# A change to a kernel

A Trainium2 kernel in raw Bass. Each change is traced through the code before it is run; then its result is given, and at the end why.

## The inputs

From the reference program:

~~~python
D_MODEL = 1024
BATCH = 1
SEQ = 128
DEPTH = 1
DEC_BATCH = 1
DEC_SEQ = 512
PAST_LEN = 128
GRID_W = 64
MIX_W = D_MODEL
LRU_W = MIX_W // 2
LRU_BLOCKS = 8
LRU_BS = LRU_W // LRU_BLOCKS
LRU_CONV = 4
LRU_PAD_L = 2
LRU_PAD_R = 1
RGLRU_C = 8.0
GLA_W = MIX_W - LRU_W
GLA_HEADS = 4
GLA_DV = GLA_W // GLA_HEADS
GLA_DK = GLA_DV // 2
GLA_QK = GLA_HEADS * GLA_DK
GLA_RANK = 16
GLA_TAU = 16.0
GLA_CHUNK = 64
N_GROUPS = 4
EXP_PER_GROUP = 4
N_EXPERTS = N_GROUPS * EXP_PER_GROUP
TOP_K_IN_GROUP = 2
D_EXPERT = 256
EPS = 1e-6
IN_SIZES = (LRU_W, LRU_W, GLA_QK, GLA_QK, GLA_W, GLA_W, 2 * GLA_RANK)
IN_SPLITS = tuple(int(s) for s in np.cumsum(IN_SIZES)[:-1])
IN_COLS = int(sum(IN_SIZES))
kernel_name = "hybrid_lru_gla_hmoe_diffusion_step"
~~~

The reference program's inputs, by name, type and shape:

~~~text
x_prompt: float32 [1, 128, 1024]
x_sample: float32 [1, 512, 1024]
state_lru: float32 [1, 1, 2, 512]
state_gla: float32 [1, 1, 2, 4, 64, 128]
c: float32 [1, 1024]
c_ctx: float32 [1024]
ada_w: float32 [1, 1024, 6144]
ada_b: float32 [1, 6144]
norm1_g: float32 [1, 1024]
w_in: float32 [1, 1024, 2592]
conv_w: float32 [1, 4, 512]
conv_b: float32 [1, 512]
lru_wr: float32 [1, 2, 8, 64, 64]
lru_br: float32 [1, 2, 512]
lru_wi: float32 [1, 2, 8, 64, 64]
lru_bi: float32 [1, 2, 512]
lru_lam: float32 [1, 2, 512]
gla_wg: float32 [1, 2, 16, 256]
gla_bg: float32 [1, 2, 256]
gla_norm_g: float32 [1, 128]
w_out: float32 [1, 1024, 1024]
norm2_g: float32 [1, 1024]
router_gw: float32 [1, 1024, 4]
router_gb: float32 [1, 4]
router_ew: float32 [1, 1024, 16]
router_eb: float32 [1, 16]
exp_w13: float32 [1, 16, 1024, 512]
exp_w2: float32 [1, 16, 256, 1024]
final_g: float32 [1024]
~~~

## The kernel

This version passes the check below. Parts that the changes do not touch are left out, as marked.

~~~python
from contextlib import ExitStack
import concourse.bass as bass
from concourse import mybir
F32 = mybir.dt.float32
I32 = mybir.dt.int32
U32 = mybir.dt.uint32
ALU = mybir.AluOpType
ACT = mybir.ActivationFunctionType
AX = mybir.AxisListType
P = 128
EPS = 1e-6
GRID_W = 64
CHUNK = 64
RGLRU_C = 8.0
GLA_TAU = 16.0
def hybrid_step(nc, x_prompt, x_sample, state_lru, state_gla, c, c_ctx, ada_w, ada_b, norm1_g, w_in,
# ... lines 17 to 19 left out
    D = x_sample.shape[2]
# ... lines 21 to 24 left out
    NT = N // P
# ... lines 26 to 36 left out
    NE = router_ew.shape[2]
# ... lines 38 to 52 left out
    with ctx:
        def sb(name, shape, dt=F32):
            return ctx.enter_context(nc.sbuf_tensor(name, shape, dt))
        def sem(name):
            return ctx.enter_context(nc.semaphore(name))
# ... lines 58 to 91 left out
        S = tmp[:, o0:o0 + 4 * NST * DV].rearrange("p (g c v) -> p g c v", g=4, c=NST)
# ... lines 93 to 100 left out
        rows = [[tmp[:, 0:D], tmp[:, D:2 * D], tmp[:, 4 * N:4 * N + D], tmp[:, 4 * N + D:4 * N + 2 * D]],
                [tmp[:, 10 * N:10 * N + D], tmp[:, 10 * N + D:10 * N + 2 * D], qk[:, 0:D], qk[:, D:2 * D]]]
        o0 = 14 * N
        h2 = tmp[:, o0:o0 + 2 * D].rearrange("p (b d) -> p b d", b=2)
# ... lines 105 to 138 left out
        zero = sb("zero", [P, P])
        ident = sb("ident", [P, P])
        ones = sb("ones", [P, P])
        before = sb("before", [P, P])
# ... lines 143 to 168 left out
        r16 = scratch_of(3, NT * NE).rearrange("p a (t e) -> p a t e", t=NT)
        csum = scratch_of(NT, NE)
        tok_sel = scratch_of(2, NT * NE)
        th_scr = csum.rearrange("p a b -> p (a b)")[:, 0:NE * (NT - 1)].rearrange("p (a b) -> p a b", a=NE)
# ... lines 173 to 177 left out
        tok_sum = scratch_of(1, NE)[:, 0, :]
# ... lines 179 to 181 left out
        rt = sb("rt", [P, 8, NT])
        xb = rt[:, :, :].rearrange("p a t -> p (a t)")[:, 0:2 * LC].rearrange("p (c s) -> p c s", c=LC)
# ... lines 184 to 200 left out
        ms = ctx.enter_context(nc.psum_tensor("ms", [P, 2, 512], F32))
# ... lines 202 to 270 left out
        took = {"A": sem("act_took"), "D": sem("dve_took")}
        sums = sem("sums")
        roots = sem("roots")
        act_chain = sem("act_chain")
        dve_chain = sem("dve_chain")
# ... lines 276 to 286 left out
        bready = sem("bready")
        diffs = sem("diffs")
        exps = sem("exps")
        qk_ready = sem("qk_ready")
        kd_ready = sem("kd_ready")
        qin_ready = sem("qin_ready")
        sg_in = sem("sg_in")
        att_ready = sem("att_ready")
        oroot = sem("oroot")
        rowsT = sem("rowsT")
        rows_t_out = sem("rows_t_out")
        rows_out = sem("rows_out")
        rows_in = [sem(f"rows_in{i}") for i in range(2)]
        mx_half = sem("mx_half")
        x1_half = sem("x1_half")
        turned_half = sem("turned_half")
        rows_half = sem("rows_half")
        router_ready = sem("router_ready")
# ... lines 305 to 310 stand in the diff
        xr_in = [sem(f"xr_in{i}") for i in range(3)]
        back_out = [sem(f"back_out{i}") for i in range(3)]
        z_half = sem("z_half")
        z_sum = sem("z_sum")
        z_root = sem("z_root")
        normed = sem("normed")
        rows_done = [sem(f"rows_done{i}") for i in range(2)]
        lfin_ready = sem("lfin_ready")
        lfinT = sem("lfinT")
        lfin_t_out = sem("lfin_t_out")
        outs = sem("outs")
        logits_ready = sem("logits_ready")
        gexp = sem("gexp")
        gready = sem("gready")
        eexp = sem("eexp")
        eready = sem("eready")
        choice = sem("choice")
        ranks = sem("ranks")
        placed = sem("placed")
        tables = sem("tables")
        gates_placed = sem("gates_placed")
        gate_table = sem("gate_table")
        routed = sem("routed")
# ... lines 334 to 384 left out
        def _(sp):
# ... lines 386 to 414 left out
            for wn, src in enumerate((lru_wr, lru_wi)):
                for s in range(2):
                    blocks = src[0, s].rearrange("(c h) a b -> h a c b", h=2)
                    for half in range(2):
                        sp.dma_start(lruw[half * LB:(half + 1) * LB, wn, s, :, half * LB:(half + 1) * LB],
                                     blocks[half]).then_inc(lruw_in, 16)
# ... lines 421 to 447 left out
            def load_row(seq, kind):
                i = 4 * seq + kind
                sp.dma_start(rows[seq][kind], rows_d[i * D:(i + 1) * D].rearrange("(a n) -> a n", a=1).to_broadcast([P, D])) \
# ... lines 451 to 453 left out
                load_row(0, kind)
            for s in range(2):
                for t in range(QT):
                    sp.dma_start(state_gla_new[0, 0, s, 2 * t:2 * t + 2].rearrange("h k v -> (h k) v"), sfin[:, 2 * t + s, :]) \
                        .then_inc(outs, 16)
            wait_taken(sp, f"oT{NT - 1}")
            for kind in range(4):
                load_row(1, kind)
            sp.wait_ge(lfin_t_out, 1)
            sp.dma_start(state_lru_new[0, 0].rearrange("s (c n) -> (s c) n", n=P), lfin_t[:, :]).then_inc(outs, 16)
            def load13(u):
                w = exp_w13[0, order_of[u]].rearrange("(k p) f -> p k f", p=P)
                sp.dma_start(e13[u % 4], w).then_inc(e13_in[u % 4], 16)
            def load2(u):
                w = exp_w2[0, order_of[u]].rearrange("(k p) f -> p k f", p=P)
                sp.dma_start(e2[u % 4], w).then_inc(e2_in[u % 4], 16)
            load13(0)
# ... lines 471 to 477 stand in the diff
            wait_taken(sp, "mx4")
            sp.wait_ge(gx_in[0], 16)
            load2(1)
            load13(2)
            load2(2)
            sp.wait_ge(logits_ready, NT)
            for i in range(2):
# ... lines 485 to 491 stand in the diff
                load13(u)
                sp.wait_ge(y_done, 2 * (u - 3))
                load2(u)
            sp.wait_ge(moe_done, 1)
            n_over = sp.value_load(eidi[0:1, NOV:NOV + 1], min_val=0, max_val=NOV)
            with sp.If(n_over > 0):
                with sp.Fori(0, NOV) as i:
                    with sp.If(n_over > i):
                        e = sp.value_load(eidi[0:1, bass.ds(i, 1)], min_val=0, max_val=NE - 1)
                        sp.dma_start(e13[0], exp_w13[0, bass.ds(e, 1)].rearrange("a (k p) f -> p (a k) f", p=P)).then_inc(ov["w"], 16)
                        sp.dma_start(e2[0], exp_w2[0, bass.ds(e, 1)].rearrange("a (k p) f -> p (a k) f", p=P)).then_inc(ov["w"], 16)
                        sp.wait_ge(ov["out"], (i + 1) * 48)
                        sp.sem_inc(ov_turns, 1)
                    sp.nop()
            sp.wait_ge(outs, 16 * (4 + 1))
        @block.gpsimd
        def _(pool):
            n_chain = [0]
            def link(ins):
                n_chain[0] += 1
                ins.then_inc(pool_chain, 1)
                pool.wait_ge(pool_chain, n_chain[0])
# ... lines 514 to 519 left out
            nc.gpsimd.memset(zero[:, :], 0.0)
            nc.gpsimd.memset(wgb[:, :], 0.0)
            link(nc.gpsimd.memset(ones[:, :], 1.0))
# ... lines 523 to 527 left out
            nc.gpsimd.affine_select(out=before[:, :], in_=ones[:, :], compare_op=ALU.is_gt, fill=0.0, base=0,
                                    pattern=[[1, P]], channel_multiplier=-1)
            nc.gpsimd.affine_select(out=mask[:, 0, :], in_=ones[:, :], compare_op=ALU.is_ge, fill=0.0, base=0,
                                    pattern=[[1, P]], channel_multiplier=-1)
            link(nc.gpsimd.affine_select(out=mask[:, 1, :], in_=ones[:, :], compare_op=ALU.is_ge, fill=0.0, base=0,
# ... lines 533 to 546 left out
            for g in range(4):
                r = 3 * (g % 2)
                last = CHUNK - 1 if g % 2 == 0 else 0
                pool.wait_ge(exps, g + 1)
                nc.gpsimd.tensor_tensor(gt[:, r + 2, :], gt[:, r + 2, :], kk[:, g // 2, :], ALU.mult).then_inc(kd_ready, 1)
                link(nc.gpsimd.tensor_copy(dec[:, g, :], qin[:, g, :].rearrange("p (c i) -> p c i", i=CHUNK)[:, :, last]))
# ... lines 553 to 566 left out
                if u >= 3 + NG:
                    pool.wait_ge(normed, u - 3 - NG + 1)
                pool.indirect_dma_start(xr[:, u % 3, :], None, xacc_d[:, :], rows_at(slot_tok[:, e:e + 1]),
                                        bounds_check=N - 1, oob_is_err=False).then_inc(xr_in[u % 3], 16)
            def put_back(u):
                e = order_of[u]
                pool.wait_ge(z_half, 2 * u + 2)
                pool.indirect_dma_start(xacc_d[:, :], rows_at(back_row[:, e:e + 1]), xr[:, u % 3, :], None,
                                        bounds_check=N - 1, oob_is_err=False).then_inc(back_out[u % 3], 16)
            def give_out(u):
                e = order_of[u]
                pool.wait_ge(normed, u - NG + 1)
                pool.indirect_dma_start(y_sample[0], rows_at(out_row[:, 0, e:e + 1]), ob[:, u % 2, :], None,
                                        bounds_check=NS - 1, oob_is_err=False).then_inc(rows_done[u % 2], 16)
                pool.indirect_dma_start(y_prompt[0], rows_at(out_row[:, 1, e:e + 1]), ob[:, u % 2, :], None,
                                        bounds_check=NP - 1, oob_is_err=False).then_inc(rows_done[u % 2], 16)
            def all_landed():
                for i in range(3):
# ... lines 585 to 593 stand in the diff
            pool.wait_ge(x1_out, 16 * NT)
            gather_residual(0)
            gather_residual(1)
            gather(3)
            for u in range(NE):
                if u + 4 < NE:
                    gather(u + 4)
                if u > NG:
                    give_out(u - 1)
                if u == 0:
                    pool.wait_ge(decoded, 1)
                if u + 1 < NE:
                    put_back(u)
                if u + 2 < NE:
                    gather_residual(u + 2)
            give_out(NE - 1)
            put_back(NE - 1)
            pool.wait_ge(moe_done, 1)
# ... lines 612 to 635 left out
        def _(act):
            A = nc.scalar.activation
            n_chain = [0]
            def chain(ins):
                n_chain[0] += 1
                ins.then_inc(act_chain, 1)
            def settle():
                act.wait_ge(act_chain, n_chain[0])
# ... lines 644 to 664 left out
            A(st[:, 2, :], st[:, 0, :], ACT.Sqrt, bias=eps[:, 0:1], scale=1 / D).then_inc(roots, 1)
            def take_xT(k):
                src = ready(f"xT{k}")
                A(hT[:, k, 0:NS], src[:, 0:NS], ACT.Identity, bias=zero[:, 0:1], scale=A1[:, k, 0:1])
                A(hT[:, k, NS:N], src[:, NS:N], ACT.Identity, bias=zero[:, 0:1], scale=A1[:, k, 1:2]).then_inc(took["A"], 1)
# ... lines 670 to 677 left out
            chain(A(lam[:, 0, :], smT[:, LAM:LAM + 8], ACT.Abs))
            settle()
            A(lam[:, 1, :], lam[:, 0, :], ACT.Exp, scale=-1.0).then_inc(lam_exp, 1)
            chain(A(hb[:, :], smT[:, BR:BR + 16], ACT.Copy, scale=0.5))
# ... lines 682 to 684 left out
            def take_xl(t):
# ... lines 686 to 690 left out
                else:
                    A(grid, src[:, 0:NS].rearrange("p (r w) -> p r w", w=GRID_W), ACT.Identity, bias=xb[:, t, 0:1])
                    A(rest, src[:, NS:N], ACT.Identity, bias=xb[:, t, 1:2]).then_inc(took["A"], 1)
            def bias_xl(t):
                grid, rest = xl_parts(t)
                act.wait_ge(took["A"], count(f"xl{t}")[1])
                A(grid, grid, ACT.Identity, bias=xb[:, t, 0:1])
                A(rest, rest, ACT.Identity, bias=xb[:, t, 1:2]).then_inc(xl_biased, 1)
            def shift_rows():
                act.wait_ge(shift_ready, 1)
                act.wait_ge(product_ready, made["xl3"])
                for k in range(0, KD, 2):
                    A(hT[:, k, 0:NS], hT[:, k, 0:NS], ACT.Identity, bias=mod[:, k, 0:1])
                    i = A(hT[:, k, NS:N], hT[:, k, NS:N], ACT.Identity, bias=mod[:, k, 1:2])
                i.then_inc(hT_ready, 1)
            def take_gates(ch):
                for s in range(2):
                    for w, dst in enumerate((tau, ix)):
                        b = 8 * w + 4 * s + ch
                        A(dst[:, 2 * (ch % 2) + s, :], ready(f"lr{ch}{s}{w}")[:, 0:N], ACT.Tanh, bias=hb[:, b:b + 1], scale=0.5) \
                            .then_inc(took["A"], 1)
            def decays(h):
                act.wait_ge(took["A"], count(f"lr{2 * h + 1}11")[1])
                for j in range(4):
# ... lines 715 to 717 left out
                    A(av[:, j, :], tau[:, j, :], ACT.Exp, bias=lam[:, 3, m:m + 1], scale=lam[:, 3, m:m + 1])
                    chain(A(tau[:, j, :], tau[:, j, :], ACT.Tanh, bias=lam[:, 4, m:m + 1], scale=lam[:, 4, m:m + 1]))
            def input_scales():
                settle()
                for j in range(4):
                    A(tau[:, j, :], tau[:, j, :], ACT.Sqrt, scale=0.25).then_inc(lru_sqrt, 1)
            def take_k(t):
                A(kk[:, t, :], ready(f"k{t}")[:, 0:N], ACT.Copy).then_inc(took["A"], 1)
            def take_q(t):
                A(q[:, t, :], ready(f"q{t}")[:, 0:N], ACT.Copy, scale=DK ** -0.5).then_inc(took["A"], 1)
# ... lines 728 to 731 left out
            def log_decays():
                act.wait_ge(conv_ready, LC)
                for g in range(4):
                    b = BG + 2 * (g % 2) + g // 2
                    A(bcum[:, g, :], ready(f"g{g}")[:, 0:N], ACT.Identity, bias=smT[:, b:b + 1]).then_inc(took["A"], 1)
                for g in range(4):
                    act.wait_ge(took["A"], count(f"g{g}")[1])
                    chain(A(softp[:, g, :], bcum[:, g, :], ACT.Abs))
                settle()
                for g in range(4):
                    chain(A(softp[:, g, :], softp[:, g, :], ACT.Exp, scale=-1.0))
                settle()
                for g in range(4):
                    A(softp[:, g, :], softp[:, g, :], ACT.Ln, bias=1.0).then_inc(zlog, 1)
            def exponentials(g):
                r = 3 * (g % 2)
                act.wait_ge(diffs, g + 1)
                chain(A(gt[:, r + 1, :], gt[:, r, :], ACT.Exp, scale=-1 / GLA_TAU))
                A(qin[:, g, :], bcum[:, g, :], ACT.Exp, scale=1 / GLA_TAU)
                act.wait_ge(act_chain, n_chain[0])
                A(gt[:, r, :], gt[:, r, :], ACT.Exp, scale=1 / GLA_TAU)
                A(gt[:, r + 2, :], gt[:, r + 2, :], ACT.Exp, scale=1 / GLA_TAU).then_inc(exps, 1)
# ... lines 754 to 809 left out
            for h in range(HEADS):
                chain(A(mixT[:, LC + h, :], mixT[:, LC + h, :], ACT.Silu))
            settle()
# ... lines 813 to 818 left out
            for t in range(NT):
# ... lines 820 to 822 left out
                for h in range(HEADS):
                    col = (h % 2) * 512 + (h // 2) * DV
                    chain(A(osq[:, h * DV:(h + 1) * DV], src[:, col:col + DV], ACT.Square, accum_out=orms[:, 0, t, h:h + 1]))
                settle()
                A(orms[:, 1, t, :], orms[:, 0, t, :], ACT.Sqrt, bias=eps[:, 0:1], scale=1 / DV).then_inc(oroot, 1)
            def take_rows(t, half):
                if t >= 2 and half == 0:
                    act.wait_ge(logits_ready, t - 1)
                dst = h2T[:, t % 2, 4 * half:4 * half + 4, :].rearrange("p k n -> p (k n)")
                if half == 0:
                    act.wait_ge(turned_half, t + 1)
                    A(dst, product(f"hh{t}")[:, 0:512], ACT.Copy).then_inc(rows_half, 1)
                else:
                    A(dst, ready(f"hh{t}")[:, 512:D], ACT.Copy).then_inc(took["A"], 1)
            def square(t, half):
                act.wait_ge(x1_half, 2 * t + half + 1)
                cols = slice(512 * half, 512 * half + 512)
                chain(A(gd[:, 0:512], xres[:, t, cols], ACT.Square, accum_out=st[:, 1 + 2 * half, t:t + 1]))
                if half == 0:
                    settle()
                    chain(A(st[:, 0, t:t + 1], st[:, 1, t:t + 1], ACT.Identity, bias=eps[:, 0:1], scale=1 / D))
            for t in range(NT):
                if t:
                    take_rows(t - 1, 0)
                    take_rows(t - 1, 1)
                square(t, 0)
                if t == NT - 1:
                    take_rows(t, 0)
                square(t, 1)
                if t == NT - 1:
# ... lines 853 to 858 stand in the diff
            A(rt[:, 0, :], rt[:, 7, :], ACT.Exp).then_inc(eexp, 1)
            def silu_of(u):
                act.wait_ge(hid, u + 1)
                if u >= 2:
                    act.wait_ge(act_ready, u - 1)
                A(sact[:, u % 2, :], ms[:, u % 2, 0:DE], ACT.Silu).then_inc(silu, 1)
            act.wait_ge(x_turned, 1)
            A(xgT[:, 0, KD // 2:, :].rearrange("p k n -> p (k n)"), ps[:, 0, 512:D], ACT.Copy).then_inc(x_taken, 1)
            silu_of(0)
            def row_roots(u):
                for h in range(2):
                    act.wait_ge(z_half, 2 * u + h + 1)
                    cols = slice(512 * h, 512 * h + 512)
                    A(sq[:, cols], xr[:, u % 3, cols], ACT.Square, accum_out=un[:, h, u:u + 1]).then_inc(z_sum, 1)
                    if h == 0:
                        act.wait_ge(z_sum, 3 * (u - NG) + 1)
                        A(un[:, 2, u:u + 1], un[:, 0, u:u + 1], ACT.Identity, bias=eps[:, 0:1], scale=1 / D).then_inc(z_sum, 1)
                act.wait_ge(z_sum, 3 * (u - NG) + 3)
                A(un[:, 3, u:u + 1], un[:, 1, u:u + 1], ACT.Sqrt, bias=un[:, 2, u:u + 1], scale=1 / D).then_inc(z_root, 1)
# ... lines 878 to 884 left out
            with act.If(n_over > 0):
                with act.Fori(0, NOV) as i:
                    with act.If(n_over > i):
                        act.wait_ge(ov["hid"], i + 1)
                        A(sact[:, 0, :], ms[:, 0, 0:DE], ACT.Silu).then_inc(ov["silu"], 1)
# ... lines 890 to 892 left out
                        A(un[:, 3, 0:1], un[:, 0, 0:1], ACT.Sqrt, bias=eps[:, 0:1], scale=1 / D).then_inc(ov["root"], 1)
# ... lines 894 to 897 left out
        def _(pe):
            mm = nc.tensor.matmul
# ... lines 900 to 904 left out
            def wide(dst, lhsT, rhs, first, last):
                for d, r in zip(halves(dst), halves(rhs)):
                    i = mm(d, lhsT, r, start=first, stop=last)
# ... lines 908 to 910 left out
            nc.tensor.transpose(ms[:, 0, 0:NSM], sm_in[0:NSM, :], ident[0:NSM, 0:NSM])
            nc.tensor.transpose(ms[:, 0, P:P + 6 * KD], adab_in, ident[0:6 * KD, 0:6 * KD]).then_inc(smt_ready, 1)
            def modulation(j):
# ... lines 914 to 920 left out
                for k in range(KD):
                    r = 32 * (k % 4)
                    i = mm(dst[r:r + 32, 0:512], vec[:, k, :], w[:, k, :], start=(k < 4), stop=(k >= 4), skip_group_check=True)
# ... lines 924 to 962 left out
            def values(t):
                dst = start(f"v{t}")
                w = weights("v")
                for k in range(KD):
                    i = mm(dst[:, 0:512], hT[:, k, t * P:(t + 1) * P], w[:, k, :], start=(k == 0), stop=(k == KD - 1))
# ... lines 968 to 988 left out
            for k in range(KD):
                r = 32 * (k % 4)
                for d, x in zip(halves(dst), halves(hT[:, k, :])):
                    i = mm(d[r:r + 2 * RANK, :], wgd[:, k, :], x, start=(k < 4), stop=(k >= 4), skip_group_check=True)
# ... lines 993 to 1023 left out
            for g in range(4):
# ... lines 1025 to 1032 left out
                for hh in range(2):
                    dst = start(f"at{g}{hh}")
                    rows_h = slice(hh * DK, (hh + 1) * DK)
                    for t in range(NT):
                        cols = slice(t * P, (t + 1) * P)
                        i = mm(dst[:, cols], gt[rows_h, r + 1, cols], gt[rows_h, r, cols], start=True, stop=True)
# ... lines 1039 to 1041 left out
                if g == 1:
                    pe.wait_ge(mod_out, 3)
                    nc.tensor.transpose(ms[0:8 * KD, 0, 0:P], A2[:, :, :].rearrange("p a k -> p (a k)"), ident[:, :]).then_inc(rowsT, 1)
                    pe.wait_ge(lfin_ready, 8)
                    nc.tensor.transpose(ms[0:8, 0, P:2 * P], lfin[:, :], ident[:, :]).then_inc(lfinT, 1)
                wait_taken(pe, f"kT{g}")
                for name, chunks in ((f"kvA{g}", range(SC)), (f"kvB{g}", range(SC, NC))):
                    dst = start(name)
                    for cn in chunks:
                        half = slice((cn % 2) * CHUNK, (cn % 2 + 1) * CHUNK)
                        col = (cn % 2) * 512 + (cn - chunks[0]) // 2 * DV
                        t = cn // 2
                        for hh in range(2):
                            h = 2 * tt + hh
                            i = mm(dst[hh * DK:(hh + 1) * DK, col:col + DV],
                                   kdT[g % 2][half, t * P + hh * DK:t * P + (hh + 1) * DK], v[half, t, h * DV:(h + 1) * DV],
# ... lines 1058 to 1066 left out
            def attend(t):
                dst = start(f"o{t}")
                cols = slice(t * P, (t + 1) * P)
                for h in range(HEADS):
# ... lines 1071 to 1073 left out
                    mm(dst[:, out], att[:, h, cols], v[:, t, h * DV:(h + 1) * DV], start=True, stop=False, skip_group_check=True)
# ... lines 1075 to 1081 left out
                    for n, (cn, s, state) in enumerate(parts):
                        r = (cn % 2) * CHUNK
                        i = mm(dst[r:r + CHUNK, out], qin[rows_h, 2 * tt + s, cn * CHUNK:(cn + 1) * CHUNK], state, start=False,
                               stop=(n == len(parts) - 1), skip_group_check=True)
# ... lines 1086 to 1097 left out
                if t:
                    turn_o(t - 1)
            attend(4)
            turn_o(3)
            def turn_rows(t, half):
                pe.wait_ge(x1_half, 2 * t + half + 1)
                dst = start(f"hh{t}")
                for k in range(4 * half, 4 * half + 4):
                    i = nc.tensor.transpose(dst[:, k * P:(k + 1) * P], xres[:, t, k * P:(k + 1) * P], ident[:, :])
                i.then_inc(product_ready if half else turned_half, 1)
            def router(t, half):
                if half:
                    wait_taken(pe, f"hh{t}")
                else:
                    pe.wait_ge(rows_half, t + 1)
                for k in range(4 * half, 4 * half + 4):
                    i = mm(ms[:, 0, t * (NG + NE):(t + 1) * (NG + NE)], h2T[:, t % 2, k, :], rwA[:, 0 if t < ST else 1, k, :],
                           start=(k == 0), stop=(k == KD - 1), skip_group_check=True)
# ... lines 1116 to 1127 stand in the diff
                    i = mm(ms[:, 1, 256:256 + NE], sel_a[:, n, t, :], tok_sel[:, n, t, :], start=(n == 0), stop=(n == 1),
                           skip_group_check=True)
                i.then_inc(tables, 1)
            wait_piece(pe, "wo0")
            wait_piece(pe, "wo1")
            pe.wait_ge(rows_t_out, 1)
            pe.wait_ge(lfin_t_out, 1)
            pe.wait_ge(yl_gated, LC)
            def mix(t, half, ks):
                w = weights(f"wo{half}")
                for k in ks:
                    i = mm(product(f"mx{t}")[:, half * 512:(half + 1) * 512], mixT[:, k, t * P:(t + 1) * P], w[:, k, :],
                           start=(k == 0), stop=(k == KD - 1))
                return i
            for t in range(NT):
                wait_taken(pe, f"oT{t}")
                start(f"mx{t}")
                mix(t, 0, range(0, 4))
# ... lines 1146 to 1151 left out
                if t == 0:
                    pe.wait_ge(shift_terms, 1)
                    mm(ms[:, 1, 0:2 * (NG + NE)], ones[:, :], shifted[:, :, :].rearrange("p s n -> p (s n)"), start=True, stop=True) \
                        .then_inc(shift_sums, 1)
                if t:
                    pe.wait_ge(router_ready, 1)
                    router(t - 1, 0)
                    router(t - 1, 1)
                mix(t, 1, range(0, 6))
                if t:
                    rank(t - 1)
                if t == NT - 1:
                    turn_rows(t, 0)
                mix(t, 1, range(6, KD)).then_inc(product_ready, 1)
                if t == 0:
                    turn_o(NT - 1)
            router(NT - 1, 0)
            table(NT - 2)
            turn_rows(NT - 1, 1)
# ... lines 1171 to 1176 stand in the diff
                i = mm(ms[:, 0, 288:288 + 2 * NE], sel_a[:, n // NT, n % NT, :],
                       gate_sel[:, n // NT, n % NT, :, :].rearrange("p h e -> p (h e)"), start=(n == 0),
                       stop=(n == 2 * NT - 1), skip_group_check=True)
            i.then_inc(gate_table, 1)
            def turn_x(u):
                b = u % 2
                pe.wait_ge(gx_in[u % 3], 16 * (u // 3 + 1))
                if u:
                    pe.wait_ge(x_taken, u)
                for k in range(KD):
                    i = nc.tensor.transpose(ps[:, 0, k * P:(k + 1) * P], gx[:, u % 3, k * P:(k + 1) * P], ident[:, :])
                    if u == 0 and k == KD // 2 - 1:
                        i.then_inc(first_turned, 1)
                i.then_inc(x_turned, 1)
            def hidden(u, ks):
                b = u % 2
                if u == 0:
# ... lines 1194 to 1199 left out
                for k in ks:
                    if u == 0 and k == KD // 2:
                        pe.wait_ge(x_taken, 1)
                    i = mm(ms[:, b, :], xgT[:, b, k, :], e13[u % 4][:, k, :], start=(k == 0), stop=(k == KD - 1))
# ... lines 1204 to 1213 left out
            def output(u):
# ... lines 1215 to 1217 left out
                for half in range(2):
                    if u:
                        pe.wait_ge(y_taken, 2 * u - 1 + half)
                    for k in range(DC):
                        i = mm(ps[:, 2, half * 512:(half + 1) * 512], aT[:, b, k, :], e2[u % 4][:, k, half * 512:(half + 1) * 512],
# ... lines 1223 to 1238 left out
            with pe.If(n_over > 0):
                pe.wait_ge(ov["sel"], 1)
                for n in range(2 * NT):
                    m = mm(ms[:, 1, 0:2 * NOV], ov_sel_a[:, n, :], ov_sel_b[:, n, :], start=(n == 0), stop=(n == 2 * NT - 1))
                m.then_inc(ov["tab"], 1)
                with pe.Fori(0, NOV) as i:
                    with pe.If(n_over > i):
# ... lines 1246 to 1251 left out
                        for k in range(KD):
                            m = mm(ms[:, 0, :], xgT[:, 0, k, :], e13[0][:, k, :], start=(k == 0), stop=(k == KD - 1))
# ... lines 1254 to 1259 left out
                        for half in range(2):
                            for k in range(DC):
                                m = mm(ps[:, 2, half * 512:(half + 1) * 512], aT[:, 0, k, :], e2[0][:, k, half * 512:(half + 1) * 512],
# ... lines 1263 to 1268 left out
        def _(dve):
            V = nc.vector
            tt_, ts_, stt = V.tensor_tensor, V.tensor_scalar, V.scalar_tensor_tensor
            n_chain = [0]
            def chain(ins):
                n_chain[0] += 1
                ins.then_inc(dve_chain, 1)
            def settle():
                dve.wait_ge(dve_chain, n_chain[0])
            def link(ins):
                chain(ins)
                settle()
# ... lines 1281 to 1284 left out
            chain(V.tensor_copy(adab[:, :], ms[:, 0, P:P + 6 * KD]))
            V.tensor_copy(smT[:, :], ms[:, 0, 0:NSM]).then_inc(smt_out, 1)
            dve.wait_ge(roots, 1)
            link(V.reciprocal(st[:, 0, :], st[:, 2, :]))
# ... lines 1289 to 1294 left out
                V.tensor_reduce(dst, src, AX.X, ALU.add).then_inc(took["D"], 1)
            def add_bias(a, b):
                wait_taken(dve, f"aT{b // 4 - 1}")
                for s in range(2):
                    chain(tt_(mod[:, a:b, s], mod[:, a:b, s], adab[:, a:b], ALU.add))
                settle()
            def first_scale(j):
# ... lines 1302 to 1304 left out
                for s in range(2):
                    i = stt(A1[:, a:a + 4, s], mod[:, KD + a:KD + a + 4, s], 1.0, smT[:, N1 + a:N1 + a + 4], ALU.add, ALU.mult)
                    if s == 0:
                        chain(i)
                i.then_inc(mod_out, 1)
                settle()
# ... lines 1311 to 1325 left out
            link(V.reciprocal(lam[:, 3, :], lam[:, 2, :]))
# ... lines 1327 to 1334 left out
            link(stt(lam[:, 5, :], lam[:, 4, :], -2.0, lam[:, 5, :], ALU.mult, ALU.add))
            chain(ts_(lam[:, 3, :], lam[:, 5, :], RGLRU_C / 2, None, ALU.mult))
# ... lines 1337 to 1341 left out
            for s in range(2):
                i = V.tensor_copy(shc[:, :, s], mod[:, 0:KD, s])
                if s == 0:
                    chain(i)
# ... lines 1346 to 1356 left out
            def convolve(ch):
# ... lines 1358 to 1360 left out
                settle()
# ... lines 1362 to 1366 left out
                link(stt(cacc[:, 0:M], xlp[:, ch, 1:M + 1], cw(1), cacc[:, 0:M], ALU.mult, ALU.add))
                link(stt(cacc[:, 0:M], xlp[:, ch, 2:M + 2], cw(2), cacc[:, 0:M], ALU.mult, ALU.add))
                grid = (lambda ap, j: ap[:, j:j + PADS].rearrange("p (r w) -> p r w", w=PAD)[:, :, 0:GRID_W])
                chain(stt(xc[:, ch, 0:NS].rearrange("p (r w) -> p r w", w=GRID_W), grid(xlp[:, ch, :], 3), cw(3), grid(cacc, 0),
                          ALU.mult, ALU.add))
                stt(xc[:, ch, NS:N], xlp[:, ch, PADS + 3:XLP], cw(3), cacc[:, PADS:M], ALU.mult, ALU.add).then_inc(conv_ready, 1)
            def gate_input(ch):
                dve.wait_ge(conv_ready, ch + 1)
                for s in range(2):
                    j = (ch % 2) * 2 + s
                    wait_taken(dve, f"lr{ch}{s}1")
                    chain(stt(ix[:, j, :], ix[:, j, :], 1.0, xc[:, ch, :], ALU.add, ALU.mult))
            def recur(h):
                for ch in (2 * h, 2 * h + 1):
                    for s in range(2):
                        j = (ch % 2) * 2 + s
                        dve.wait_ge(lru_sqrt, 4 * h + j + 1)
                        link(stt(tau[:, j, :], av[:, j, :], 1.0, tau[:, j, :], ALU.add, ALU.mult))
# ... lines 1385 to 1387 left out
                        for part, init in ((slice(0, NS), hcol), (slice(NS, N), 0.0)):
                            xs = ix[:, j, part][:, rev]
                            chain(V.tensor_tensor_scan(tau[:, j, part][:, rev], av[:, j, part][:, rev], xs, init, ALU.mult, ALU.add))
                        settle()
# ... lines 1392 to 1395 left out
                    if ch % 2 == 0:
                        chain(i)
                i.then_inc(lru_done, 1)
            def cumulate():
                for g in range(4):
                    dve.wait_ge(zlog, g + 1)
                    link(stt(bcum[:, g, :], bcum[:, g, :], 0.0, softp[:, g, :], ALU.min, ALU.subtract))
# ... lines 1403 to 1421 left out
            def modulation():
                add_bias(2 * KD, 6 * KD)
                for s in range(2):
                    chain(V.tensor_copy(A2[:, 4 * s + 0, :], mod[:, 2 * KD:3 * KD, s]))
                    chain(stt(A2[:, 4 * s + 1, :], mod[:, 4 * KD:5 * KD, s], 1.0, smT[:, N2:N2 + KD], ALU.add, ALU.mult))
                    chain(V.tensor_copy(A2[:, 4 * s + 2, :], mod[:, 3 * KD:4 * KD, s]))
                    i = V.tensor_copy(A2[:, 4 * s + 3, :], mod[:, 5 * KD:6 * KD, s])
                    if s == 0:
                        chain(i)
# ... lines 1431 to 1433 left out
            def differences(g):
                r = 3 * (g % 2)
                s = g % 2
                mid, last = (CHUNK // 2 - 1, CHUNK - 1) if s == 0 else (CHUNK // 2, 0)
# ... lines 1438 to 1442 left out
                chain(tt_(chunks(gt[:, r, :]), b, b[:, :, mid:mid + 1].to_broadcast([P, NC, CHUNK]), ALU.subtract))
                tt_(chunks(gt[:, r + 2, :]), b[:, :, last:last + 1].to_broadcast([P, NC, CHUNK]), b, ALU.subtract).then_inc(diffs, 1)
# ... lines 1445 to 1462 left out
            def carry(g):
# ... lines 1464 to 1471 left out
                for a, b in zip(seq[:-1], seq[1:]):
                    after = S[:, g, state_slot(s, b), :]
                    i = stt(after, state, dec[:, g, a:a + 1], kv(a, src, 0), ALU.mult, ALU.add)
# ... lines 1475 to 1482 left out
                stt(sfin[:, g, :], after, dec[:, g, b:b + 1], kv(b, src, SC), ALU.mult, ALU.add).then_inc(took["D"], 1)
# ... lines 1484 to 1495 left out
            for g in range(4):
# ... lines 1497 to 1503 left out
                if g == 2:
                    dve.wait_ge(rowsT, 1)
                    dve.wait_ge(lfinT, 1)
                    V.tensor_copy(rows_t[:, :], ms[0:8 * KD, 0, 0:P]).then_inc(rows_t_out, 1)
                    V.tensor_copy(lfin_t[:, :], ms[0:8, 0, P:2 * P]).then_inc(lfin_t_out, 1)
                carry(g)
            def normed_o(t):
                dve.wait_ge(oroot, t + 1)
                link(V.reciprocal(orms[:, 2, t, :], orms[:, 1, t, :]))
# ... lines 1513 to 1517 left out
            def gated_o(t):
                m = mixT[:, LC:, t * P:(t + 1) * P]
                stt(m, ready(f"oT{t}")[:, 0:512].rearrange("p (h n) -> p h n", h=HEADS), smT[:, GN:GN + 1], m,
# ... lines 1521 to 1531 left out
            for s in range(2):
# ... lines 1533 to 1535 left out
                if s == 0:
                    chain(i)
            i.then_inc(shift_terms, 1)
            dve.wait_ge(shift_terms, 1)
            for s in range(2):
                i = tt_(rwA[:, s, :, :].rearrange("p k n -> p n k"), rwn,
                        A2[:, 4 * s + 1:4 * s + 2, :].to_broadcast([P, NG + NE, KD]), ALU.mult)
                if s == 0:
                    chain(i)
            i.then_inc(router_ready, 1)
            def residual(t, half):
                seq = 0 if t < ST else 1
                cols = slice(512 * half, 512 * half + 512)
                if half == 0:
                    dve.wait_ge(rows_in[seq], 16 * 4)
                    dve.wait_ge(mx_half, t + 1)
                    link(tt_(mtmp[:, cols], product(f"mx{t}")[:, cols], rows[seq][0][:, cols], ALU.mult))
                else:
                    tt_(mtmp[:, cols], ready(f"mx{t}")[:, cols], rows[seq][0][:, cols], ALU.mult).then_inc(took["D"], 1)
# ... lines 1555 to 1558 left out
            def scaled_rows(t, half):
                seq = 0 if t < ST else 1
                cols = slice(512 * half, 512 * half + 512)
                if t >= 2 and half == 0:
                    dve.wait_ge(h2_out[t % 2], 16 * (t // 2))
                dve.wait_ge(x1_half, 2 * t + half + 1)
                chain(tt_(h2[:, t % 2, cols], xres[:, t, cols], rows[seq][1][:, cols], ALU.mult))
            def normed_rows(t):
                dve.wait_ge(roots, 2 + t)
                link(V.reciprocal(rt[:, 2, t:t + 1], rt[:, 1, t:t + 1]))
                stt(h2[:, t % 2, :], h2[:, t % 2, :], rt[:, 2, t:t + 1], rows[0 if t < ST else 1][2], ALU.mult, ALU.add).then_inc(h2_ready, 1)
            def by_group(ap):
                return ap.rearrange("p (g e) -> p g e", g=NG)
            def choose(t):
                seq = 0 if t < ST else 1
                dve.wait_ge(logits_ready, t + 1)
                if t == 0:
                    chain(V.memset(lg[:, :, NE + NG:], -3.0e38))
                    chain(V.memset(le8[:, NG:], -3.0e38))
                link(stt(lg[:, t, 0:NE + NG], ms[:, 0, t * (NG + NE):(t + 1) * (NG + NE)], rt[:, 2, t:t + 1], cb[:, seq, :],
                         ALU.mult, ALU.add))
                def largest(n, values):
                    link(V.max(top8[:, n, t, :], values))
                    link(V.max_index(at8[:, n, :], top8[:, n, t, :], values))
                largest(0, lg[:, t, NE:])
                link(tt_(r4[:, 2, t, :], numbers[:, 0:NG], at8[:, 0, 0:1].to_broadcast([P, NG]), ALU.is_equal))
                group = r4[:, 2, t, :].rearrange("p (g a) -> p g a", a=1).to_broadcast([P, NG, EG])
                link(tt_(by_group(oh_scr[:, 0, t, :]), by_group(lg[:, t, 0:NE]), group, ALU.mult))
                link(V.tensor_reduce(le8[:, 0:EG], oh_scr[:, 0, t, :].rearrange("p (g e) -> p e g", g=NG), AX.X, ALU.add))
                largest(1, le8[:, :])
                link(tt_(r4[:, 3:5, t, :], numbers[:, 0:EG].rearrange("p (a e) -> p a e", a=1).to_broadcast([P, 2, EG]),
                         at8[:, 1, 0:2].rearrange("p (i a) -> p i a", a=1).to_broadcast([P, 2, EG]), ALU.is_equal))
                chain(ts_(rt3[:, 0, :].rearrange("p (i t) -> p t i", i=2)[:, t, :], at8[:, 1, 0:2], 0.5 / EG, None, ALU.mult))
                pair = r4[:, 3:5, t, :].rearrange("p i (a e) -> p i a e", a=1).to_broadcast([P, 2, NG, EG])
                link(tt_(r16[:, 0:2, t, :].rearrange("p i (g e) -> p i g e", g=NG), pair,
                         r4[:, 2, t, :].rearrange("p (i g a) -> p i g a", i=1, a=1).to_broadcast([P, 2, NG, EG]), ALU.mult))
                tt_(r16[:, 2, t, :], r16[:, 0, t, :], r16[:, 1, t, :], ALU.add).then_inc(choice, 1)
# ... lines 1596 to 1604 stand in the diff
                rk = ms[:, 1, 128 + t * NE:128 + (t + 1) * NE].rearrange("p (a e) -> p a e", a=1).to_broadcast([P, 2, NE])
                link(tt_(oh_scr[:, :, t, :], r16[:, 0:2, t, :], rk, ALU.mult))
                mine = rank.rearrange("p (i t) -> p t i", i=2)[:, t, :]
                link(V.tensor_reduce(mine, oh_scr[:, :, t, :], AX.X, ALU.add))
                tt_(sel_a[:, :, t, :], numbers[:, :].rearrange("p (a n) -> p a n", a=1).to_broadcast([P, 2, P]),
                    mine.rearrange("p (i a) -> p i a", a=1).to_broadcast([P, 2, P]), ALU.is_equal).then_inc(placed, 1)
# ... lines 1611 to 1619 stand in the diff
                scaled_rows(t, 0)
                if t >= 2:
                    gather_table(t - 2)
                if t == 0:
                    dve.wait_ge(shift_sums, 1)
                    link(tt_(cb[:, :, :], ms[:, 1, 0:2 * (NG + NE)].rearrange("p (s n) -> p s n", s=2),
                             rbias[:, :].rearrange("p (a e) -> p a e", a=1).to_broadcast([P, 2, NG + NE]), ALU.add))
                if t:
                    choose(t - 1)
# ... lines 1629 to 1636 stand in the diff
            tt_(rt[:, 7, :], top8[:, 1, :, 1], top8[:, 1, :, 0], ALU.subtract).then_inc(eready, 1)
            link(stt(rt3[:, 1, :], rank, float(P), rt3[:, 0, :], ALU.is_ge, ALU.add))
            when = rt3[:, 1, :].rearrange("p (i t) -> p i t", i=2)
            last = rt3[:, 2, :].rearrange("p (i t) -> p i t", i=2)
            link(tt_(last, when, when[:, ::-1, :], ALU.is_gt))
            link(tt_(gate_sel[:, :, :, 1, :], r16[:, 0:2, :, :],
                     last.rearrange("p i (t a) -> p i t a", a=1).to_broadcast([P, 2, NT, NE]), ALU.mult))
            dve.wait_ge(tables, NT)
            stt(slot_tok[:, 0:NE], ms[:, 1, 256:256 + NE], float(N), tok_sum, ALU.add, ALU.add).then_inc(routed, 1)
            dve.wait_ge(gexp, 1)
            dve.wait_ge(eexp, 1)
            link(V.tensor_reduce(rt[:, 5, :], r4[:, 1, :, :], AX.X, ALU.add))
            link(ts_(rt[:, 2, :], rt[:, 0, :], 1.0, None, ALU.add))
            link(tt_(rt[:, 2, :], rt[:, 2, :], rt[:, 5, :], ALU.mult))
            link(V.reciprocal(rt[:, 6, :], rt[:, 2, :]))
            link(tt_(rt[:, 7, :], rt[:, 6, :], rt[:, 0, :], ALU.mult))
            gates_of = rt[:, 6:8, :].rearrange("p i (t a) -> p i t a", a=1).to_broadcast([P, 2, NT, NE])
            tt_(gate_sel[:, :, :, 0, :], r16[:, 0:2, :, :], gates_of, ALU.mult).then_inc(gates_placed, 1)
            oh = r16[:, 0:2, :, :]
            def decode(units, step):
# ... lines 1657 to 1659 left out
                step(stt(out_row[:, 0, units], code, float(FAR - FIN), scr, ALU.add, ALU.add))
                step(ts_(scr, code, float(FIN + NS), -float(FAR), ALU.is_ge, ALU.mult))
                step(stt(out_row[:, 1, units], code, float(FAR - FIN - NS), scr, ALU.add, ALU.add))
# ... lines 1663 to 1674 left out
            link(V.tensor_copy(cnt[:, 0, :], ms[:, 0, 256:256 + NE]))
            chain(V.tensor_copy(slot_gate[:, 0:NE], ms[:, 0, 288:288 + NE]))
            link(stt(coded[:, 0, 0:NE], ms[:, 0, 288 + NE:288 + 2 * NE], float(FIN), slot_tok[:, 0:NE], ALU.mult, ALU.add))
            def count_units(part):
                if part == 0:
                    pick(number, across(numbers[:, 0:NE]))
                    full_units(cnt[:, 1, :], cnt[:, 0, :], ALU.is_gt, NE, th_scr[:, 0:NE, :])
                    link(V.tensor_tensor_scan(cnt[:, 2, :], ones[:, 0:NE], cnt[:, 1, :], 0.0, ALU.mult, ALU.add))
                    link(stt(cnt[:, 3, :], cnt[:, 2, :], float(NE - 1), cnt[:, 1, :], ALU.add, ALU.subtract))
                elif part == 1:
                    pick(base, across(cnt[:, 3, :]))
                    full_units(beyond, rank, ALU.is_ge, 2 * NT, th_scr[:, 0:2 * NT, :])
                    link(stt(pos, beyond, -float(P), rank, ALU.mult, ALU.add))
                    link(tt_(base, base, beyond, ALU.add))
                    link(tt_(base, base, number, ALU.subtract))
                    link(stt(base, beyond, 1.0, base, ALU.min, ALU.mult))
# ... lines 1691 to 1703 left out
            def activate(u):
# ... lines 1705 to 1709 left out
                stt(act_sb[:, b, :], sact[:, b, :], slot_gate[:, e:e + 1], ms[:, b, DE:2 * DE], ALU.mult, ALU.mult).then_inc(act_ready, 1)
# ... lines 1711 to 1719 left out
            link(tt_(rows[1][3], rows[1][3], rows[0][3], ALU.subtract))
            def row_gates(u):
# ... lines 1722 to 1724 left out
                link(stt(g2, rows[1][3], prompt[:, e:e + 1], rows[0][3], ALU.mult, ALU.add))
# ... lines 1726 to 1734 left out
            def norm_rows(u):
                dve.wait_ge(z_root, u - NG + 1)
                link(V.reciprocal(un[:, 4, u:u + 1], un[:, 3, u:u + 1]))
# ... lines 1738 to 1741 left out
                stt(ob[:, u % 2, :], xr[:, u % 3, :], un[:, 4, u:u + 1], fing, ALU.mult, ALU.mult).then_inc(normed, 1)
# ... lines 1743 to 1759 left out
            with dve.If(n_over > 0):
# ... lines 1761 to 1775 left out
                tt_(ov_sel_b[:, :, NOV:2 * NOV], ov_sel_b[:, :, NOV:2 * NOV], each(rt[:, 6:8, :].rearrange("p i t -> p (i t)"), NOV),
# ... lines 1777 to 1784 left out
                step(V.tensor_copy(slot_gate[:, units], ms[:, 1, NOV:2 * NOV]))
                step(ts_(coded[:, 0, units], ms[:, 1, 0:NOV], float(N), None, ALU.add))
# ... lines 1787 to 1791 left out
                with dve.Fori(0, NOV) as i:
                    with dve.If(n_over > i):
# ... lines 1794 to 1800 left out
                        stt(g2, rows[1][3], ov_num[:, 1:2], rows[0][3], ALU.mult, ALU.add).then_inc(ov["g2"], 1)
# ... lines 1802 to 1804 left out
                        stt(act_sb[:, 0, :], sact[:, 0, :], ov_num[:, 0:1], ms[:, 0, DE:2 * DE], ALU.mult, ALU.mult).then_inc(ov["act"], 1)
# ... lines 1806 to 1814 left out
                        V.reciprocal(un[:, 4, 0:1], un[:, 3, 0:1]).then_inc(ov["rec"], 1)
                        dve.wait_ge(ov["rec"], i + 1)
                        stt(ob[:, 0, :], xr[:, 0, :], un[:, 4, 0:1], fing, ALU.mult, ALU.mult).then_inc(ov["fin"], 1)
# ... lines 1818 to 1842 left out
~~~

## The check

Each version is built for the chip and then run in the instruction-level simulator with its race detector on. The run must end, and the outputs must be finite and agree with the reference within bounds. A version can fail by a data race, a semaphore race, a deadlock, NaN or inf, wrong values, a read of memory that it has not written, or a refusal by the build. The simulator fills memory that was never written with NaN and refuses most reads of bytes that still belong to an earlier tile. The race detector takes semaphore waits and drains, with what follows from them, as order. Queue order serves between TensorE's matmuls and transposes, except in the row-tile case below; on another engine it does not order a compute instruction's write after an earlier compute instruction's read, whatever the distance. It also counts as data races, when nothing orders them, two engines on one PSUM bank and 32-partition quadrant, reads included; two matmuls from different row tiles of one tiling mode into one bank and quadrant; and two Pool instructions in which different Q7 cores both read or both write the same 16 partitions, the cores being counted from each operand's start partition. A wait on an engine's compute instruction covers its earlier compute instructions. Most reads of SBUF or PSUM bytes last written under another tensor's name are refused, padding included.

## Change 1, to the kernel above

~~~diff
--- before.py
+++ after.py
@@ -305,6 +305,10 @@
         shift_terms = sem("shift_terms")
         shift_sums = sem("shift_sums")
         h2_ready = sem("h2_ready")
+        last_inverse = sem("last_inverse")
+        last_scaled = sem("last_scaled")
+        summed = sem("summed")
+        gathered = sem("gathered")
         h2_out = [sem(f"h2_out{i}") for i in range(2)]
         x1_out = sem("x1_out")
         decoded = sem("decoded")
@@ -471,7 +475,7 @@
             load2(0)
             load13(1)
             for t in range(NT):
-                sp.wait_ge(h2_ready, t + 1)
+                sp.wait_ge(h2_ready, t + 1 if t < NT - 1 else NT + 1)
                 sp.dma_start(h2_d[t * P:(t + 1) * P, :], h2[:, t % 2, :]).then_inc(h2_out[t % 2], 16)
                 sp.wait_ge(x1_half, 2 * t + 2)
                 sp.dma_start(xacc_d[t * P:(t + 1) * P, :], xres[:, t, :]).then_inc(x1_out, 16)
@@ -485,7 +489,7 @@
                 sp.wait_ge(h2_out[i], 16 * ((NT - i + 1) // 2))
             load13(3)
             load2(3)
-            sp.wait_ge(h2_ready, NT)
+            sp.wait_ge(h2_ready, NT + 1)
             sp.dma_start(fing, final_g.rearrange("(a n) -> a n", a=1).to_broadcast([P, D])).then_inc(fg_in, 16)
             for u in range(4, NE):
                 sp.wait_ge(hid, u - 3)
@@ -585,9 +589,12 @@
                     pool.wait_ge(back_out[i], 16 * ((NE - i + 2) // 3))
                 for i in range(2):
                     pool.wait_ge(rows_done[i], 32 * (NE - NG) // 2)
-            pool.wait_ge(routed, 1)
+            last = (NT - 1) % 2
+            pool.wait_ge(last_scaled, 1)
+            nc.gpsimd.tensor_tensor(h2[:, last, 512:D], h2[:, last, 512:D], rows[1][2][:, 512:D], ALU.add).then_inc(h2_ready, 1)
             for i in range(2):
                 pool.wait_ge(h2_out[i], 16 * ((NT - i + 1) // 2))
+            pool.wait_ge(routed, 1)
             gather(0)
             gather(1)
             gather(2)
@@ -853,6 +860,9 @@
                     take_rows(t, 1)
                 settle()
                 A(rt[:, 1, t:t + 1], st[:, 3, t:t + 1], ACT.Sqrt, bias=st[:, 0, t:t + 1], scale=1 / D).then_inc(roots, 1)
+            act.wait_ge(last_inverse, 1)
+            last = h2[:, (NT - 1) % 2, 512:D]
+            A(last, last, ACT.Identity, bias=zero[:, 0:1], scale=rt[:, 2, NT - 1:NT]).then_inc(last_scaled, 1)
             act.wait_ge(gready, 1)
             A(r4[:, 1, :, :], r4[:, 0, :, :], ACT.Exp).then_inc(gexp, 1)
             act.wait_ge(eready, 1)
@@ -1116,12 +1126,16 @@
                 if half:
                     i.then_inc(logits_ready, 1)
             def rank(t):
+                dst = ms[:, 1, 128 + t * NE:128 + (t + 1) * NE]
+                if t == NT - 1:
+                    pe.wait_ge(gathered, NT - 1)
+                else:
+                    pe.wait_ge(choice, t + 1)
+                if t:
+                    pe.wait_ge(summed, t)
+                    mm(dst, ones[:, :], csum[:, t - 1, :], start=True, stop=False, skip_group_check=True)
                 pe.wait_ge(choice, t + 1)
-                dst = ms[:, 1, 128 + t * NE:128 + (t + 1) * NE]
-                i = mm(dst, before[:, :], r16[:, 2, t, :], start=True, stop=(t == 0), skip_group_check=True)
-                if t:
-                    i = mm(dst, ones[:, :], csum[:, t - 1, :], start=False, stop=True, skip_group_check=True)
-                i.then_inc(ranks, 1)
+                mm(dst, before[:, :], r16[:, 2, t, :], start=(t == 0), stop=True, skip_group_check=True).then_inc(ranks, 1)
             def table(t):
                 pe.wait_ge(placed, t + 1)
                 for n in range(2):
@@ -1171,6 +1185,7 @@
             router(NT - 1, 1)
             rank(NT - 1)
             table(NT - 1)
+            pe.wait_ge(summed, NT)
             pe.wait_ge(gates_placed, 1)
             mm(ms[:, 0, 256:256 + NE], ones[:, :], csum[:, NT - 1, :], start=True, stop=True, skip_group_check=True)
             for n in range(2 * NT):
@@ -1596,9 +1611,10 @@
                 chain(ts_(tok_sel[:, :, t, :], r16[:, 0:2, t, :], tokid[:, t:t + 1], None, ALU.mult))
                 dve.wait_ge(choice, t + 1)
                 if t:
-                    chain(tt_(csum[:, t, :], csum[:, t - 1, :], r16[:, 2, t, :], ALU.add))
+                    dve.wait_ge(summed, t)
+                    tt_(csum[:, t, :], csum[:, t - 1, :], r16[:, 2, t, :], ALU.add).then_inc(summed, 1)
                 else:
-                    chain(V.tensor_copy(csum[:, 0, :], r16[:, 2, 0, :]))
+                    V.tensor_copy(csum[:, 0, :], r16[:, 2, 0, :]).then_inc(summed, 1)
             rank, number, base, beyond, pos, unit = (rt2[:, n, :] for n in range(6))
             def put(t):
                 dve.wait_ge(ranks, t + 1)
@@ -1611,9 +1627,19 @@
             def gather_table(t):
                 dve.wait_ge(tables, t + 1)
                 if t:
-                    link(tt_(tok_sum, ms[:, 1, 256:256 + NE], tok_sum, ALU.add))
+                    i = tt_(tok_sum, ms[:, 1, 256:256 + NE], tok_sum, ALU.add)
                 else:
-                    link(V.tensor_copy(tok_sum, ms[:, 1, 256:256 + NE]))
+                    i = V.tensor_copy(tok_sum, ms[:, 1, 256:256 + NE])
+                i.then_inc(gathered, 1)
+                dve.wait_ge(gathered, t + 1)
+            def half_normed():
+                t = NT - 1
+                settle()
+                dve.wait_ge(roots, 2 + t)
+                V.reciprocal(rt[:, 2, t:t + 1], rt[:, 1, t:t + 1]).then_inc(last_inverse, 1)
+                dve.wait_ge(last_inverse, 1)
+                half = h2[:, t % 2, 0:512]
+                stt(half, half, rt[:, 2, t:t + 1], rows[1][2][:, 0:512], ALU.mult, ALU.add).then_inc(h2_ready, 1)
             dve.wait_ge(consts, 3)
             for t in range(NT):
                 residual(t, 0)
@@ -1629,8 +1655,10 @@
                     put(t - 1)
                 residual(t, 1)
                 scaled_rows(t, 1)
-                normed_rows(t)
+                if t < NT - 1:
+                    normed_rows(t)
             gather_table(NT - 2)
+            half_normed()
             choose(NT - 1)
             put(NT - 1)
             tt_(r4[:, 0, :, :], lg[:, :, NE:NE + NG], top8[:, 0, :, 0:1].to_broadcast([P, NT, NG]), ALU.subtract).then_inc(gready, 1)
~~~

### Trace

1. Hunks in order.
- Four new semaphores: `last_inverse`, `last_scaled`, `summed`, `gathered`.
- SP: the last `h2_d` store waits for `h2_ready` NT+1.
- SP: the `fing` load waits for `h2_ready` NT+1.
- Pool: adds `rows[1][2][:, 512:D]` into `h2[:, last, 512:D]` and increments `h2_ready`; the `routed` wait moves down.
- ACT: scales `h2[:, last, 512:D]` in place by `rt[:, 2, NT-1:NT]`.
- PE `rank`: matmul order swapped, new waits, bank `ms[:, 1]`.
- PE: waits for `summed` NT before the `csum` count matmul.
- DVE `choose`: `csum` writes increment `summed` in place of `dve_chain`.
- DVE `gather_table`: `gathered` replaces `link`; new `half_normed`.
- DVE loop: `normed_rows(4)` is replaced by `half_normed()` after `gather_table(NT-2)`.

2. Numbers. N = 512 + 128 = 640, NT = 5, NE = 16, NG = 4, ST = 4, `last` = 0. Tile 4 is sequence 1, so `rows[1][2]` equals the old operand.

3. `h2_ready` counts. DVE gives 1..4 from `normed_rows(0..3)`; `half_normed` and Pool each give one more, total 6. SP waits 1, 2, 3, 4, then 6, 6. Could Pool's increment stand in for a DVE one at value 4? Pool waits `last_scaled`, ACT waits `last_inverse`, and that comes from DVE's reciprocal in `half_normed`, issued after `normed_rows(3)`. A wait on an engine's compute instruction covers its earlier compute instructions, so increments 1..4 precede Pool's. Value 5 has two possible sources, but no printed wait asks for 5; 6 needs both. Pool's `h2_out` waits then follow SP's store, which Pool's own increment enables beforehand: no cycle.

4. The halves of `h2[:, 0]`. `scaled_rows(4, 1)` writes columns 512:1024 under `chain`; `half_normed` opens with `settle()`, and `last_inverse` follows, so ACT's read and write are ordered behind it. Pool follows through `last_scaled`. DVE touches only 0:512 meanwhile. The earlier store of tile 2 from slot 0 is covered by `dve.wait_ge(h2_out[t % 2], 16 * (t // 2))` = 32 in `scaled_rows(4, 0)`. All Pool operands are SBUF, start at partition 0 and span 128 partitions, so each core keeps its own 16. `rows[1][2]` was loaded before `rows_in[1]` reached 64, which DVE waited for in `residual(4, 0)`. The arithmetic, scale then add, matches the old `stt`.

5. Later writers of `rows[1][2]` = `qk[:, 0:D]`. The `fing` wait was raised to 6, so that load follows Pool's read. The allocations of `gx`, `e13` and `fing` are left out; `load13(3)` follows both `h2_out` waits and so the last store, which follows Pool's add.

6. ACT's read of `rt[:, 2, 4:5]`. It is written by the reciprocal that increments `last_inverse`. The next DVE write is `link(ts_(rt[:, 2, :], rt[:, 0, :], 1.0, None, ALU.add))`. Can it overtake ACT's read? It follows `dve.wait_ge(gexp, 1)` and `dve.wait_ge(eexp, 1)`, both incremented by ACT instructions later than the scale, which cover it. `choose(4)` reads the same column after `dve.wait_ge(last_inverse, 1)`.

7. Deadlock around ACT. ACT increments `roots` to 6 at t = 4 before waiting on `last_inverse`. DVE needs `tables` 4 for `gather_table(3)`: PE runs `router(4, 0)`, `table(3)`, needing `rows_half` 5 and `placed` 4, neither depending on `roots` 6. `take_rows(4, 1)` needs `turn_rows(4, 1)`, issued after `table(3)`, as before. `gready` comes after `half_normed`. Every wait is met.

8. `summed`. `choose(t)` increments it to t+1, waiting for t first, so the read of `csum[:, t-1]` is ordered. PE `rank(t)` waits `summed` t before reading `csum[:, t-1]`, and waits 5 before reading `csum[:, 4]`. One source only. The removed `chain` also ordered the `csum` write against later DVE use: `th_scr` aliases `csum` and is written in `count_units`, after `link(V.tensor_copy(cnt[:, 0, :], ms[:, 0, 256:256 + NE]))`. That copy reads PE's count matmul; the waits before it are left out, and in the passing code some wait on PE must already order that read, which now carries `summed` 5 with it.

9. `tok_sel` in `choose`. `chain(ts_(tok_sel...))` is still covered for PE by `placed`, a later DVE instruction.

10. Bank `ms[:, 1]`, t < 4. `rank(t)` first waits `choice` t+1, as before. DVE order in trip t+1 is `gather_table(t-1)`, `choose(t)`, `put(t)`, so DVE's reads of the bank in `gather_table(t-1)` and `put(t-1)` precede the instruction incrementing `choice` t+1. For t = 0 the `cb` read of `ms[:, 1, 0:40]` precedes `choose(0)`.

11. Bank `ms[:, 1]`, t = 4. The first matmul now runs before `choice` 5, after `pe.wait_ge(gathered, NT - 1)`. `gathered` reaches 4 at `gather_table(3)`, which follows `put(3)` on DVE. Does DVE read bank 1 between that and `ranks` 5? `half_normed` is SBUF only; `choose(4)` reads `ms[:, 0, ...]`, bank 0. ACT's first printed read of `ms` after this is `silu_of`, much later. The next bank 1 reader, `put(4)`, waits `ranks` 5.

12. Accumulation bits. The Trainium skill's "PSUM — Partial Sum Buffer" page states that a first matmul clears the written-bits of the whole bank on the quadrants it writes, so a second group opened in between would break the sum. For t ≥ 1 the `ones`·`csum` matmul has `start=True` and the `before` matmul `start=False`; only a semaphore wait lies between them on PE, so no other matmul clears the bits. For t = 0 the single matmul has `start=True`. At t = 4 the clear also hits bits of columns 256:272, but `table(4)` restarts with `start=(n == 0)`. Data in other columns stays. The sum is the same as before.

13. `gather_table`. `gathered` t+1 is waited on DVE straight away, giving the same order as `link` for the `tok_sum` read-modify-write. The later read of `tok_sum` in the `slot_tok` `stt` is covered by the wait at t = 3. `n_chain` is counted at trace time, so dropping these links leaves `settle()` consistent. PE's `table(t)` overwrite of columns 256:272 waits `placed` t+1, later than `gather_table(t-1)`.

14. Moved `routed` wait. Pool still waits for it before `gather(0)`. The new Pool add no longer sits behind `routed`, and needs nothing from it. Its Pool neighbours are the earlier `tensor_tensor` and `tensor_copy` loop, plus lines left out, and then DMAs behind waits. Four more semaphores are taken; the total cannot be formed from printed lines.

15. Weighing. No printed line shows a race, a cycle or a changed value. The riskiest new access is the early write into bank `ms[:, 1]` in `rank(4)`, closed by `pe.wait_ge(gathered, NT - 1)`; next is the two-source `h2_ready`, closed by waiting for 6 and by the `last_inverse` chain. Remaining risk lies in aliases left out and in how the mixed increments are judged. The version is expected to pass.

Verdict before the run: it passes the check (chance of passing: 80 in 100).

### Result

The version passed the check. It also gave the right result on a Trainium2 chip.

## Why change 1 passed

A near version failed with a data race:

~~~text
PsumBankConflict: PSUM bank conflict (core 0): DVE READ(ms) and the earlier PE WRITE(ms) both use PSUM bank 7, partitions 0-31, and nothing orders them: the earlier instruction is PE instruction #887 and engine DVE is only synchronized with PE instructions through #872.
Prior Instruction I-2401 :  PE Matmult wait:S[summed]>=1 out=[dt.float32@ms_set+656:[[1024, 128], [1, 16]]] in=[dt.float32@tmp_set+14644:[[15623, 128], [1, 16]], dt.float32@ones_set:[[128, 128], [1, 128]]] start_tensor_calc=True stop_tensor_calc=False tile_size=(128, 128) tile_position=(0, 0) 
[cut]
~~~

From that version to this one:

~~~diff
--- before.py
+++ after.py
@@ -309,4 +309,5 @@
         last_scaled = sem("last_scaled")
         summed = sem("summed")
+        gathered = sem("gathered")
         h2_out = [sem(f"h2_out{i}") for i in range(2)]
         x1_out = sem("x1_out")
@@ -1127,4 +1128,8 @@
             def rank(t):
                 dst = ms[:, 1, 128 + t * NE:128 + (t + 1) * NE]
+                if t == NT - 1:
+                    pe.wait_ge(gathered, NT - 1)
+                else:
+                    pe.wait_ge(choice, t + 1)
                 if t:
                     pe.wait_ge(summed, t)
@@ -1623,7 +1628,9 @@
                 dve.wait_ge(tables, t + 1)
                 if t:
-                    link(tt_(tok_sum, ms[:, 1, 256:256 + NE], tok_sum, ALU.add))
+                    i = tt_(tok_sum, ms[:, 1, 256:256 + NE], tok_sum, ALU.add)
                 else:
-                    link(V.tensor_copy(tok_sum, ms[:, 1, 256:256 + NE]))
+                    i = V.tensor_copy(tok_sum, ms[:, 1, 256:256 + NE])
+                i.then_inc(gathered, 1)
+                dve.wait_ge(gathered, t + 1)
             def half_normed():
                 t = NT - 1
~~~

The riskiest place is PSUM bank `ms[:, 1]` in `rank(t)`. The reordering makes `mm(dst, ones[:, :], csum[:, t - 1, :], start=True, ...)` the first write, and its data need only `summed` t. DVE reads the same bank after that increment: `put(t - 1)` and `gather_table(t - 1)`, which reads `ms[:, 1, 256:256 + NE]`. The check counts two engines on one bank and quadrant as a race whatever the columns; the Trainium skill's "PSUM — Partial Sum Buffer" page states the same, and adds that colliding readers mostly get wrong data.

The near version lacked the opening waits. Its message names I-2401, waiting `summed`>=1 and writing `ms_set+656`: 512 + 128 + 16, the first matmul of `rank(1)`. The unordered DVE read is likely `gather_table(0)`, since `put(0)` precedes `table(0)` and is covered through `placed`.

For t < 4, `pe.wait_ge(choice, t + 1)` closes it: the increment comes from a DVE instruction after `gather_table(t - 1)` and `put(t - 1)`. In the unchanged kernel the `choice` wait stood before both matmuls and gave this protection. For t = 4, `pe.wait_ge(gathered, NT - 1)` waits for `gather_table(3)`, DVE's last bank 1 read before `put(4)`, and that semaphore comes from the increment added in `gather_table`.

The trace in hindsight. Steps 10 and 11 decided it: they closed bank `ms[:, 1]` with the `choice` wait for t < 4 and the `gathered` wait for t = 4, and the near version's run punishes the absence of the first at `rank(1)`; that the second is needed at t = 4 follows from the code, not from that run. Steps 5, 8 and 14 rested on left-out lines; step 8 guessed at a DVE wait on PE before the `cnt` copy. The pass settles, for the check, the doubts of steps 5, 8, 14 and 15: the aliases of `csum` and `rows[1][2]`, the two-source `h2_ready`, and the semaphore total.

To carry over. When a matmul is moved ahead of the wait that used to precede it, list every VectorE or ScalarE access to its PSUM bank, at any column, and check that the matmul's remaining waits cover each one on every loop trip.
